# A change to a kernel

A Trainium2 kernel in raw Bass. Each change is traced through the code before it is run; then its result is given, and at the end why.

## The inputs

From the reference program:

~~~python
D_MODEL = 1024
BATCH = 1
SEQ = 512
DEPTH = 2
DEC_BATCH = 1
DEC_SEQ = 256
PAST_LEN = 128
HEAD_DIM = 64
N_ATT_HEADS = 8
N_KV_HEADS = 2
ATT_WIDTH = N_ATT_HEADS * HEAD_DIM
KV_WIDTH = N_KV_HEADS * HEAD_DIM
WINDOW = 128
BLOCK = 128
ROT_DIM = HEAD_DIM // 4
ROPE_THETA = 500000.0
MLSTM_WIDTH = D_MODEL - ATT_WIDTH
N_MLSTM_HEADS = 4
MLSTM_HEAD_DIM = MLSTM_WIDTH // N_MLSTM_HEADS
CHUNK = 128
CONV_WIDTH = 3
MIX_WIDTH = ATT_WIDTH + MLSTM_WIDTH
OFF_AQ = 0
OFF_AK = OFF_AQ + ATT_WIDTH
OFF_AV = OFF_AK + KV_WIDTH
OFF_MQ = OFF_AV + KV_WIDTH
OFF_MK = OFF_MQ + MLSTM_WIDTH
OFF_MV = OFF_MK + MLSTM_WIDTH
OFF_MO = OFF_MV + MLSTM_WIDTH
OFF_G = OFF_MO + MLSTM_WIDTH
N_GATE_COLS = 4 * N_MLSTM_HEADS
IN_WIDTH = OFF_G + N_GATE_COLS
N_MEM = 256
N_X_HEADS = 4
X_HEAD_DIM = D_MODEL // N_X_HEADS
N_EXPERTS = 16
N_GROUPS = 4
EXPERTS_PER_GROUP = N_EXPERTS // N_GROUPS
TOP_K = 2
D_FF_EXPERT = 512
MOE_BLOCK = 128
ALPHA = (2.0 * DEPTH) ** 0.25
BETA = (8.0 * DEPTH) ** -0.25
~~~

The reference program's inputs, by name, type and shape:

~~~text
x_prompt: float32 [1, 512, 1024]
x_sample: float32 [1, 256, 1024]
mem_prompt: float32 [1, 256, 1024]
mem_sample: float32 [1, 256, 1024]
w_in: float32 [2, 1024, 2832]
gate_bias: float32 [2, 16]
conv_w: float32 [2, 3, 1024]
conv_b: float32 [2, 1024]
attn_sink: float32 [2, 8]
attn_norm_g: float32 [2, 512]
mlstm_norm_g: float32 [2, 512]
w_out: float32 [2, 1024, 1024]
ln1_g: float32 [2, 1024]
ln1_b: float32 [2, 1024]
wq_mem: float32 [2, 1024, 1024]
wkv_mem: float32 [2, 1024, 2048]
wo_mem: float32 [2, 1024, 1024]
ln2_g: float32 [2, 1024]
ln2_b: float32 [2, 1024]
router_w: float32 [1024, 16]
router_bias: float32 [16]
w_gate: float32 [2, 16, 1024, 512]
w_up: float32 [2, 16, 1024, 512]
w_down: float32 [2, 16, 512, 1024]
ln3_g: float32 [2, 1024]
ln3_b: float32 [2, 1024]
~~~

## The kernel

This version passes the check below. Parts that the changes do not touch are left out, as marked.

~~~python
from contextlib import ExitStack
from collections import namedtuple
import numpy as np
import concourse.bass as bass
from concourse import mybir
F32 = mybir.dt.float32
F32R = mybir.dt.float32r
I32 = mybir.dt.int32
U32 = mybir.dt.uint32
ALU = mybir.AluOpType
ACT = mybir.ActivationFunctionType
AX = mybir.AxisListType
P = 128
DEPTH = 2
D = 1024
# ... lines 16 to 18 left out
NC = T // P
CHUNKS = tuple(n // P for n in SEQS)
BASE = (0, CHUNKS[0])
SEQ_OF = tuple(s for s in range(2) for _ in range(CHUNKS[s]))
# ... lines 23 to 26 left out
ATT = NH * HD
# ... lines 28 to 40 left out
NE = 16
# ... lines 42 to 44 left out
BLOCKS = (2 * T - NE) // P + NE
# ... lines 46 to 53 left out
C_ID, C_STRICT, C_ONES, C_MASK = 0, 128, 256, 384
# ... lines 55 to 160 left out
NSPREAD = 3
# ... lines 162 to 280 left out
def build_program(nc, x_prompt, x_sample, memory, w_kvg, w_in, gate_bias, conv_w, conv_b, attn_sink,
# ... lines 282 to 288 left out
    with ExitStack() as ctx:
        def sb(name, cols, dt=F32):
            return ctx.enter_context(nc.sbuf_tensor(name, [P, cols], dt))
        def sem(name):
            s = ctx.enter_context(nc.semaphore(name))
            return s
# ... lines 295 to 301 left out
        x_t, x_parts = sb_both("x", NC * D)
# ... lines 303 to 306 left out
        y_t, y_parts = sb_both("mixed", NC * D)
# ... lines 308 to 312 left out
        gmix = sb("mixer_norm_gains", D)
# ... lines 314 to 322 left out
        st = sb("small", 120)
        block_tokens = sb("block_tokens", ID_COLS)
        ident = cst[:, C_ID:C_ID + P]
# ... lines 326 to 380 left out
        lng = z[:, 0:D]
        lnb = z[:, D:2 * D]
# ... lines 383 to 407 left out
        gw = y_t[:, NC * D - ATT:NC * D - ATT + 2 * NC]
        y_ids = y_t[:, NC * D - ATT + 2 * NC:NC * D - ATT + 4 * NC].bitcast(I32)
        tokens = rrow[:, 0:NC * ID_COLS].rearrange("p (c n) -> p c n", c=NC)
        early = [mix[:, 12800:13824], z[:, 2048:3072], y_t[:, 3584:4608], y_t[:, 4608:5632], xb]
# ... lines 412 to 417 stand in the diff
        pick = [y_t[:, 2560 + c * P:2560 + c * P + P] for c in range(NC)]
        first_x = y_t[:, 3584:4608]
        slot_numbers = y_t[:, 3328:3456]
        def late(c):
            return mix[:, (c - NSPREAD) * D:(c - NSPREAD) * D + D]
        gathered = [sem(f"outputs_gathered{i}") for i in range(len(early))]
        gathered_late = {c: sem(f"late_outputs_gathered{c}") for c in range(NSPREAD, NC)}
        def gathers_into(layer, i):
            n = len(early)
            return 16 * (layer * len(range(i % n, len(early_rows), n)) + i // n + 1)
# ... lines 428 to 440 left out
        combined = sem("lower_outputs_combined")
        zeros_stored = sem("zeros_stored")
        out_stored = sem("out_stored")
# ... lines 444 to 472 left out
        mask_ready = sem("expert_mask_ready")
        tokens_loaded = sem("token_numbers_loaded")
        slots_ready = sem("slots_ready")
        ids_ready = sem("block_experts_ready")
# ... lines 477 to 482 stand in the diff
        x_left_ready = sem("last_chunk_left_half_ready")
        scattered = sem("slots_scattered")
        x_saved = sem("x_rows_saved")
        mem_hi = sem("memory_high_part_ready")
# ... lines 487 to 489 left out
        ln_gained = sem("layer_output_times_gain")
        ln_scaled = sem("layer_output_scaled")
        x_out = sem("layer_output_ready")
        experts = [ExpertSems(*(sem(f"{name}_{layer}") for name in ExpertSems._fields)) for layer in range(DEPTH)]
# ... lines 494 to 499 left out
        def bank_of(key):
            return banks[TILES[now[0]][key][0]]
# ... lines 502 to 523 left out
        with nc.Block() as block:
            @block.sync
            def _(sp):
# ... lines 527 to 541 left out
                for l in range(DEPTH):
                    now[0] = l
                    moe = experts[l]
                    for name, _ in UNITS[SLOTS:]:
# ... lines 546 to 561 left out
                        if name in ZERO_FILLS and l == 0:
# ... lines 563 to 568 left out
                            b0 = n * ZERO_FILLS.index(name)
# ... lines 570 to 596 left out
                    if l < DEPTH - 1:
                        sp.dma_start(kvg_raw, by_k(w_kvg[l + 1])).then_inc(kvg_loaded, 16)
                    sp.wait_ge(ids_ready, 1 * l + 1)
                    n_blocks = sp.value_load(r_nbi[0:1, 0:1], min_val=NE, max_val=BLOCKS)
                    with sp.Fori(1, n_blocks) as b:
# ... lines 602 to 614 left out
                    if l < DEPTH - 1:
                        now[0] = l + 1
                        sp.wait_ge(moe.g_filled, n_blocks + 1)
                        load_half(sp, l + 1, "q0")
                        sp.wait_ge(moe.u_filled, n_blocks + 1)
                        load_half(sp, l + 1, "q1")
                        for c in range(NC):
                            sp.wait_ge(x_out, 6 * l + c + 1)
                            sp.dma_start(x_home[c * P:(c + 1) * P, :], x[:, c, :]).then_inc(x_kept, 16)
                            if c == 2:
                                sp.wait_ge(moe.y_filled, 2 * n_blocks + 1)
                                load_half(sp, l + 1, "mk0")
                        now[0] = l
# ... lines 628 to 635 stand in the diff
                    now[0] = l
                    moe = experts[l]
                    tile_filled(pool, ("kvg", NC - 1))
                    nc.gpsimd.memset(va[:, :, :, MD:MD + 1], 1.0).then_inc(ones_made, 1)
# ... lines 640 to 668 left out
                    n_blocks = pool.value_load(r_nbi[0:1, 0:1], min_val=NE, max_val=BLOCKS)
                    load_tokens(slice(1, 2))
                    pool.wait_ge(x_saved, 96 * l + 16 * NC)
                    def next_block(b, at):
                        pool.wait_ge(moe.ids_loaded, 16 * b + 16)
                        pool.sem_inc(moe.gather_turn, 1)
                        gather_block()
                        pool.wait_ge(moe.x_loaded, 16 * b + 16)
                        pool.sem_inc(moe.gather_turn, 1)
                        load_tokens(at)
                    for c in range(NC):
                        if c:
                            pool.wait_ge(moe.xT_filled, 2 * c + 2)
                        next_block(c, slice(c + 2, c + 3))
# ... lines 683 to 685 left out
                    with pool.Fori(NC, n_blocks - 1) as b:
# ... lines 687 to 693 left out
                    pool.wait_ge(moe.y_stored, 32 * n_blocks)
                    pool.sem_inc(moe.all_stored, 1)
                    pool.wait_ge(moe.all_stored, 1)
                    for i, (c, a) in enumerate(early_rows):
                        if i >= len(early):
                            pool.wait_ge(combined, 9 * l + i - len(early) + 1)
                        ids = (y_ids, r_stored_ids)[a]
                        gather_outputs(early[i % len(early)], ids[:, c:c + 1], gathered[i % len(early)])
                    pool.wait_ge(moe.y_stored, 32 * n_blocks + 32)
                    pool.sem_inc(moe.all_stored, 1)
                    pool.wait_ge(moe.all_stored, 2)
                    for c in range(NSPREAD, NC):
                        gather_outputs(late(c), y_ids[:, NC + c:NC + c + 1], gathered_late[c])
                    if l == DEPTH - 1:
                        pool.wait_ge(ln_rows_loaded[2], 32 * l + 32)
                        for c in range(NC - 1):
                            pool.wait_ge(ln_scaled, c + 1)
                            nc.gpsimd.tensor_tensor(x[:, c, :], x[:, c, :], lnb, ALU.add).then_inc(x_out, 1)
            @block.scalar
            def _(act):
                for l in range(DEPTH):
# ... lines 715 to 725 left out
                    def rstd(out, var, n, scale, eps):
                        step(nc.scalar.activation(out, var, ACT.Ln, bias=eps, scale=scale))
                        return nc.scalar.activation(out, out, ACT.Exp, scale=-0.5)
                    def drain_copy(key, out, cols, parts=P):
                        tile_filled(act, key)
                        nc.scalar.activation(out, bank_of(key)[0:parts, 0:cols], ACT.Copy).then_inc(drain_sem(key), 1)
                        tile_drained(act, key)
                    act.preload_act_table_set("natural_log_exp_and_others")
                    def load_rows(layer):
                        for dst, src in ((gbias[:, :], gate_bias), (sink[:, :], attn_sink), (gmix[:, 0:ATT], attn_norm_g),
                                         (gmix[:, ATT:D], mlstm_norm_g)):
                            act.dma_start(dst, src[layer].partition_broadcast(P)).then_inc(rows_loaded, 16)
                    def drain_q(c):
                        tile_filled(act, ("q", c))
                        nc.scalar.activation(y[:, c, 0:ATT].rearrange("p (j t d) -> p t j d", j=GRP, t=NKV),
                                             bank_of(("q", c))[:, :].rearrange("p (t j d) -> p t j d", j=GRP, t=NKV),
                                             ACT.Copy).then_inc(drain_sem(("q", c)), 1)
                        tile_drained(act, ("q", c))
                    def high(key, out, n=4):
                        tile_filled(act, key)
                        nc.scalar.activation(out, bank_of(key)[:, :].rearrange("p (k t) -> p k t", k=n), ACT.Copy).then_inc(turned, 1)
# ... lines 747 to 749 left out
                    def split(name):
                        if name == "kvg":
                            act.wait_ge(kvg_loaded, 16 * now[0] + 16)
                            nc.scalar.activation(kvg_hi, kvg_raw, ACT.Copy).then_inc(w_hi, 1)
                        elif name == "wx3":
                            act.wait_ge(w3_loaded, 32 * now[0] + 32)
                            step(nc.scalar.activation(w3_hi[:, 0:5, :], w3_raw[0], ACT.Copy))
                            nc.scalar.activation(w3_hi[:, 5:8, :], w3_raw[1], ACT.Copy).then_inc(w_hi, 1)
                        else:
                            act.wait_ge(unit_loaded[slot_of(name)], loads_of(name))
                            nc.scalar.activation(half_hi(name), half_raw(name), ACT.Copy).then_inc(w_hi, 1)
# ... lines 761 to 763 left out
                    else:
                        act.wait_ge(x_out, 6 * l)
# ... lines 766 to 785 left out
                    nc.scalar.activation(rows[:, 1, 512:T], bank_of(("gs",))[0:8, 256:512], ACT.Copy).then_inc(drain_sem(("gs",)), 1)
# ... lines 787 to 793 left out
                    for c in range(NC):
                        key = ("qt", c)
                        tile_filled(act, key)
                        nc.scalar.activation(qT[:, :, c * P:(c + 1) * P],
                                             bank_of(key)[:, :].rearrange("p (j t) -> p j t", j=GRP), ACT.Copy).then_inc(drain_sem(key), 1)
                        tile_drained(act, key)
                    act.wait_ge(z_ready, 2 * l + 1)
                    nc.scalar.activation(rows[:, 5, :], rows[:, 5, :], ACT.Exp, scale=-1.0).then_inc(z_ready, 1)
                    act.wait_ge(z_ready, 2 * l + 2)
                    def stream_tile(key):
                        if key[0] == "cv":
# ... lines 805 to 812 left out
                            nc.scalar.activation(esc[:, 0:n], esc[:, 0:n], ACT.Exp, scale=-1.0).then_inc(cv_exp, 1)
                            own(cv_exp)
                        elif key[0] == "v":
                            _, c, h = key
                            tile_filled(act, key)
                            nc.scalar.activation(va[:, c, 2 * h:2 * h + 2, 0:MD],
                                                 bank_of(key)[:, 0:HALF_UNIT].rearrange("p (h d) -> p h d", h=2),
                                                 ACT.Copy).then_inc(drain_sem(key), 1)
                            tile_drained(act, key)
                        else:
                            _, c, h = key
                            o_ = y[:, c, ATT + HALF_UNIT * h:ATT + HALF_UNIT * (h + 1)]
                            act.wait_ge(o_ready, 12 * l + STREAM.index(key) - 27)
                            step(nc.scalar.activation(o_, o_, ACT.Exp, scale=-1.0))
                            step(nc.scalar.activation(o_, o_, ACT.Ln, bias=one))
                            nc.scalar.activation(o_, o_, ACT.Exp, scale=-1.0).then_inc(o_sig, 1)
# ... lines 829 to 836 left out
                    for i in range(13):
                        w = slot_tiles(i)
                        if i:
                            n = keys_of(GROUP_ORDER[i - 1][0])[1] * P
                            for j in range(GRP):
                                key = ("pt", i - 1, j)
                                tile_filled(act, key)
                                nc.scalar.activation(ptb[:, j, 0:n], bank_of(key)[:, 0:n], ACT.Copy).then_inc(drain_sem(key), 1)
# ... lines 845 to 860 left out
                    def drain_turned(key, c, h):
                        tile_filled(act, key)
                        nc.scalar.activation(xT[:, 4 * h:4 * h + 4, c * P:(c + 1) * P],
                                             bank_of(key)[:, :].rearrange("p (k t) -> p k t", k=4), ACT.Copy).then_inc(drain_sem(key), 1)
                        tile_drained(act, key)
                    pairs = []
                    for g in range(10):
                        if g < 8:
                            h, s = ML_GROUPS[g]
                            n = CHUNKS[s]
                            for d in range(2):
                                key = ("rb", g, d)
                                tile_filled(act, key)
                                nc.scalar.activation(rbc[:, d, 0:n * P], bank_of(key)[:, 0:n * P], ACT.Copy).then_inc(drain_sem(key), 1)
# ... lines 875 to 877 left out
                            for sc in range(n):
                                for d in range(2):
# ... lines 880 to 885 left out
                                    nc.scalar.activation(dec[:, len(pairs) % 2, d, 0:(hi - lo) * P], rbc[:, d, lo * P:hi * P], ACT.Exp,
                                                         scale=-1.0, bias=zn[:, col:col + 1]).then_inc(d_exp, 1)
# ... lines 888 to 903 left out
                    def load_ln(i, g_, b_):
                        act.dma_start(lng, g_[l].partition_broadcast(P)).then_inc(ln_rows_loaded[i], 16)
                        act.dma_start(lnb, b_[l].partition_broadcast(P)).then_inc(ln_rows_loaded[i], 16)
# ... lines 907 to 918 left out
                    for h in range(2):
                        nc.scalar.activation(memT_hi[:, 4 * h:4 * h + 4, :], mem_raw[:, 4 * h:4 * h + 4, :], ACT.Copy).then_inc(mem_hi, 1)
# ... lines 921 to 928 left out
                    for q in range(8):
# ... lines 930 to 933 left out
                        for key in QUARTERS[q]:
                            if key[0] == "km":
                                drain_copy(key, km[:, key[1], :], 512)
                            else:
                                tile_filled(act, key)
                                nc.scalar.activation(vm[:, 2 * key[2]:2 * key[2] + 2, 256 * key[1]:256 * key[1] + 256],
                                                     bank_of(key)[:, :].rearrange("p (m n) -> p m n", m=2), ACT.Copy).then_inc(drain_sem(key), 1)
# ... lines 941 to 949 left out
                    def drain_qx(j, s):
                        key = ("qx", j, s)
                        tile_filled(act, key)
                        if s == 0:
                            nc.scalar.activation(qx_seq[0][:, j, :, :], bank_of(key)[:, :].rearrange("p (g t) -> p g t", g=2),
                                                 ACT.Copy).then_inc(drain_sem(key), 1)
                        else:
                            nc.scalar.activation(qx_seq[1][:, j, :], bank_of(key)[:, 0:256], ACT.Copy).then_inc(drain_sem(key), 1)
# ... lines 958 to 970 left out
                    for i in range(12):
# ... lines 972 to 985 left out
                        if i:
# ... lines 987 to 993 left out
                            nc.scalar.activation(xpt[:, 2 * hp:2 * hp + 2, :, (c % 2) * P:(c % 2 + 1) * P],
                                                 bank_of(key)[:, :].rearrange("p (h m t) -> p h m t", h=2, m=MC),
                                                 ACT.Copy).then_inc(drain_sem(key), 1)
# ... lines 997 to 1009 left out
                    nc.scalar.activation(xpt[:, 2 * hp:2 * hp + 2, :, P:2 * P],
                                         bank_of(key)[:, :].rearrange("p (h m t) -> p h m t", h=2, m=MC),
                                         ACT.Copy).then_inc(drain_sem(key), 1)
# ... lines 1013 to 1015 left out
                    def split_part(i, signal, blocks):
                        raw, _, hi = expert_part(i)
                        act.wait_ge(signal, 16 * blocks)
                        nc.scalar.activation(hi, raw, ACT.Copy).then_inc(moe.high_ready, 1)
                    for key in ROUTER_ORDER:
# ... lines 1021 to 1024 left out
                        elif key[0] == "rl":
                            c0, n = ROUTER_PARTS[key[1]]
                            tile_filled(act, key)
                            nc.scalar.activation(r_s[:, c0 * NE:(c0 + n) * NE], bank_of(key)[:, 0:n * NE], ACT.Exp,
                                                 scale=-1.0).then_inc(drain_sem(key), 1)
# ... lines 1030 to 1039 left out
                    if l < DEPTH - 1:
# ... lines 1041 to 1046 left out
                    def block_xT():
                        for h in range(2):
                            nc.scalar.activation(xbT_hi[:, 4 * h:4 * h + 4, :], banks[h][:, :].rearrange("p (k t) -> p k t", k=4),
                                                 ACT.Copy).then_inc(moe.xT_high_ready, 1)
# ... lines 1051 to 1054 left out
                    n_blocks = act.value_load(r_nbi[0:1, 0:1], min_val=NE, max_val=BLOCKS)
                    act.sem_inc(moe.g_ready, 1)
                    act.sem_inc(moe.yl_ready, 1)
                    act.sem_inc(moe.y_stored, 32)
                    by_block = slots_y.rearrange("(b p) d -> b p d", p=P)
                    def expert_block(b, last):
                        y_at = last_yb if last else yb
# ... lines 1062 to 1065 left out
                        nc.scalar.activation(hbT[:, 0:2, :], banks[4][:, 0:256].rearrange("p (k t) -> p k t", k=2), ACT.Copy).then_inc(moe.hTl_ready, 1)
# ... lines 1067 to 1070 left out
                        nc.scalar.activation(hbT[:, 2:4, :], banks[3][:, 256:512].rearrange("p (k t) -> p k t", k=2), ACT.Copy).then_inc(moe.hT_ready, 1)
                        if last:
                            act.wait_ge(spread_turned, l + 1)
                            nc.scalar.activation(spread_t[:, :], banks[0][:, 0:NSPREAD * P], ACT.Copy).then_inc(spread_ready, 1)
                        if not last:
                            split_part(0, moe.ga_loaded, b + 2)
                        elif l < DEPTH - 1:
# ... lines 1078 to 1082 left out
                        nc.scalar.activation(y_at[:, 0:512], banks[5][:, :], ACT.Copy).then_inc(moe.yl_ready, 1)
                        act.wait_ge(moe.yl_ready, b + 2)
# ... lines 1085 to 1089 left out
                        else:
                            act.wait_ge(moe.y_filled, 2 * b + 3)
                            nc.scalar.activation(y_at[:, 512:D], banks[6][:, :], ACT.Copy).then_inc(moe.yr_ready, 1)
                        act.wait_ge(moe.yr_ready, b + 2)
                        act.dma_start(by_block[b, :, 512:D], y_at[:, 512:D]).then_inc(moe.y_stored, 16)
                        if last and l < DEPTH - 1:
# ... lines 1096 to 1098 left out
                    with act.Fori(0, n_blocks - 1) as b:
                        expert_block(b, False)
                    expert_block(n_blocks - 1, True)
                    act.preload_act_table_set("natural_log_exp_and_others")
                    for c in range(NC + 2):
                        if l < DEPTH - 1 and 1 <= c <= NC:
                            now[0] = l + 1
                            for h in range(2):
                                high_x(("xn", c - 1, h), c - 1, h)
                            now[0] = l
# ... lines 1109 to 1117 stand in the diff
                                drain_q(c - 2)
                            if c == NC - 1:
                                split("mk0")
                            now[0] = l
            @block.vector
            def _(dve):
                for l in range(DEPTH):
# ... lines 1125 to 1221 left out
                    def scans(src_a, src_b, op0, op1, out):
                        for lo, n in ((0, 512), (512, 256)):
                            w = slice(lo, lo + n)
                            v.tensor_tensor_scan(r[2][:, w], src_a[:, w], src_b[:, w], 0.0, op0, op1)
                            back = slice(lo + n - 1, lo - 1 if lo else None, -1)
# ... lines 1227 to 1234 left out
                    def tile_finish(i):
                        key = STREAM[i]
                        if key[0] == "cv":
                            _, j, s = key
                            n, lo = SEQS[s], BASE[s] * P
# ... lines 1240 to 1249 left out
                    def stream_tile(key):
# ... lines 1251 to 1266 left out
                        if key[0] == "o":
# ... lines 1268 to 1272 left out
                            dve.sem_inc(o_ready, 1)
# ... lines 1274 to 1575 left out
                    dve.sem_inc(moe.low_ready, 3)
                    dve.sem_inc(moe.h_done, 1)
                    dve.sem_inc(moe.yr_ready, 1)
# ... lines 1579 to 1589 left out
                    step(v.bn_stats(stats[:, 6:12], x[:, 5, 512:D]))
                    v.bn_aggr(st[:, 42:44], stats).then_inc(ln_var, 1)
                    own(ln_var)
                    for h in range(2):
                        xh, w = x[:, 5, 512 * h:512 * h + 512], slice(512 * h, 512 * h + 512)
# ... lines 1595 to 1597 left out
                        v.scalar_tensor_tensor(out=xh, in0=xh, scalar=st[:, 43:44], in1=lnb[:, w], op0=ALU.mult,
# ... lines 1599 to 1646 left out
                    for a, s_ in ((0, sa), (1, sb_)):
                        step(v.tensor_tensor(by_chunk(r_t1, NC), by_chunk(r_slot, NC), s_.unsqueeze(2).broadcast_to([P, NC, NE]), ALU.is_equal))
                        step(v.tensor_tensor(r_t1, r_t1, r_w, ALU.mult))
                        step(v.tensor_reduce(gw[:, a * NC:(a + 1) * NC], by_chunk(r_t1, NC), AX.X, ALU.add))
# ... lines 1651 to 1653 left out
                    step(v.scalar_tensor_tensor(out=r_gw_stored, in0=r_last_slot, scalar=0.0, in1=gw[:, NC:2 * NC],
# ... lines 1655 to 1658 left out
                    for c in range(NSPREAD):
                        v.tensor_scalar(spread_rows[c], slot_numbers, r_last_slot[:, c:c + 1], gw[:, NC + c:NC + c + 1],
                                        ALU.is_equal, ALU.mult).then_inc(spread_made, 1)
                    for c in range(NSPREAD, NC):
                        v.tensor_scalar(late_scale[c], ident, gw[:, NC + c:NC + c + 1], None, ALU.mult).then_inc(spread_made, 1)
                    n_blocks = dve.value_load(r_nbi[0:1, 0:1], min_val=NE, max_val=BLOCKS)
                    if l < DEPTH - 1:
# ... lines 1666 to 1668 left out
                    def add_stored(i):
                        c, a = early_rows[i]
                        w = (gw, r_gw_stored)[a][:, c:c + 1]
                        dve.wait_ge(gathered[i % len(early)], gathers_into(l, i))
                        v.scalar_tensor_tensor(out=x[:, c, :], in0=early[i % len(early)], scalar=w, in1=x[:, c, :],
                                               op0=ALU.mult, op1=ALU.add).then_inc(combined, 1)
                        dve.wait_ge(combined, 9 * l + i + 1)
                    def expert_block(b, last):
# ... lines 1677 to 1682 left out
                            low_block_xT(b + 1)
                            low_part(0, 4 * b + 5)
                            low_part(1, 4 * b + 6)
                        else:
# ... lines 1687 to 1692 stand in the diff
                            now[0] = l
                        if not last:
                            dve.wait_ge(moe.y_stored, 32 * b + 32)
                            dve.wait_ge(moe.y_filled, 2 * b + 3)
                            v.tensor_copy(yb[:, 512:D], banks[6][:, :]).then_inc(moe.yr_ready, 1)
                            low_part(2, 4 * b + 7)
                            low_part(3, 4 * b + 8)
                    with dve.Fori(0, n_blocks - 1) as b:
                        expert_block(b, False)
                    expert_block(n_blocks - 1, True)
                    dve.wait_ge(ln_rows_loaded[2], 32 * l + 32)
                    def combine(c):
                        xc = x[:, c, :]
                        if l == DEPTH - 1:
                            if c >= 2:
                                dve.wait_ge(ln_scaled, c - 1)
                            o = 40 + 2 * (c % 2)
                            stats = st[:, 70:82]
                            for h in range(2):
                                tile_filled(dve, ("sq", c, h))
                                step(v.bn_stats(stats[:, 6 * h:6 * h + 6], bank_of(("sq", c, h))[:, :]))
# ... lines 1714 to 1716 left out
                        if c < NSPREAD:
# ... lines 1718 to 1720 left out
                                tile_filled(dve, ("sp", c, h))
                                v.tensor_tensor(xh, xh, bank_of(("sp", c, h))[:, :], ALU.add).then_inc(drain_sem(("sp", c, h)), 1)
                            for h in range(2):
                                tile_drained(dve, ("sp", c, h))
                            now[0] = l
                        else:
                            dve.wait_ge(gathered_late[c], l * 16 + 16)
                            step(v.scalar_tensor_tensor(out=xc, in0=late(c), scalar=gw[:, NC + c:NC + c + 1],
# ... lines 1729 to 1734 left out
                    def gain_summed(c):
                        o = 40 + 2 * (c % 2)
                        for h in range(2):
                            v.scalar_tensor_tensor(out=x[:, c, 512 * h:512 * h + 512], in0=bank_of(("sq", c, h))[:, :],
# ... lines 1739 to 1744 stand in the diff
                        xc, o = x[:, c, :], 40 + 2 * (c % 2)
                        dve.wait_ge(ln_rstd, 18 * l + 12 + c + 1)
                        v.scalar_tensor_tensor(out=xc, in0=xc, scalar=st[:, o + 1:o + 2], in1=lnb,
                                               op0=ALU.mult, op1=ALU.add).then_inc(x_out, 1)
# ... lines 1749 to 1753 left out
                    if l < DEPTH - 1:
                        for c in range(NC):
# ... lines 1756 to 1764 left out
                            if c + 1 >= NSPREAD and c + 1 < NC:
                                add_stored(c + 4)
# ... lines 1767 to 1772 left out
                        now[0] = l + 1
                        low_weights("mk0")
                        now[0] = l
                    else:
# ... lines 1777 to 1787 stand in the diff
                    now[0] = l
                    moe = experts[l]
                    def take(key):
                        b, use = TILES[now[0]][key]
                        if use:
                            pe.wait_ge(drained[b], use)
                        return banks[b]
                    def done(ins, key):
                        ins.then_inc(filled[TILES[now[0]][key][0]], 1)
                    def unit_ready(name):
                        pe.wait_ge(w_lo, len(SPLITS) * l + SPLITS[name] + 1)
                    def spread_last(name, c):
                        pe.wait_ge(spread_ready, l)
                        for h in range(2):
# ... lines 1802 to 1818 stand in the diff
                                ins = pe.matmul(ps, lhs[i](k), rhs[j](k), start=k == 0 and a == 0, stop=k == ks - 1 and a == 2)
                        return ins
                    def by_token(c, lo):
                        return lambda k: x_hi[:, k, c * P:(c + 1) * P], lo
                    def columns(name, at=0, n=HALF_UNIT):
                        hi, lo = half_hi(name), half_lo(name)
                        return lambda k: hi[:, k, at:at + n], lambda k: lo[:, k, at:at + n]
                    def turn4(key, source):
                        ps = take(key)
                        for k in range(4):
                            ins = pe.transpose(ps[:, k * P:(k + 1) * P], source(k), ident)
                        done(ins, key)
                    def product(key, n, lhs, rhs, ks=KD):
                        ps = take(key)
                        for k in range(ks):
                            ins = pe.matmul(ps[:, 0:n], lhs(k), rhs(k), start=(k == 0), stop=(k == ks - 1))
                        done(ins, key)
                    def turn_x(c):
                        if l:
                            pe.wait_ge(x_out, 6 * l - 6 + c + 1)
# ... lines 1839 to 1842 left out
                    def first_products(c, part):
                        tokens_of = by_token(c, lambda k: x_lo[:, c, k, :])
                        if part == "kvg":
# ... lines 1846 to 1849 left out
                            ps = take(key)
                            done(three(ps[:, 0:KVG], tokens_of, (lambda k: kvg_hi[:, k, :], lambda k: kvg_lo[:, k, :])), key)
                        else:
                            key = ("q", c)
                            ps = take(key)
# ... lines 1855 to 1857 left out
                            done(three(ps[:, HALF_UNIT:512], tokens_of, columns("q1")), key)
# ... lines 1859 to 1872 left out
                    for name, g in (("gi", 0), ("gf", 1)):
                        ps = take((name,))
                        for c in range(4):
                            ins = pe.transpose(ps[0:8, c * P:(c + 1) * P], gate_cols(c, g), ident)
                        done(ins, (name,))
                    ps = take(("gs",))
                    for g in range(2):
                        for c in (4, 5):
                            o = g * 256 + (c - 4) * P
                            ins = pe.transpose(ps[0:8, o:o + P], gate_cols(c, g), ident)
                    done(ins, ("gs",))
                    pe.wait_ge(k_roped, 1 * l + 1)
                    for name, cs in (("kt0", range(0, 4)), ("kt1", range(4, 6))):
                        ps = take((name,))
                        for c in cs:
                            o = (c - cs[0]) * P
                            ins = pe.transpose(ps[:, o:o + P], kv[:, c, 0:P], ident)
                        done(ins, (name,))
# ... lines 1891 to 1894 left out
                    ps = take(("cw",))
                    done(pe.transpose(ps[:, 0:32], z[0:32, 0:P], ident[0:32, 0:32]), ("cw",))
                    def turn_gates():
                        pe.wait_ge(z_ready, 2 * l + 2)
                        ps = take(("zt",))
                        for a, row in ((0, 4), (1, 5)):
                            for c in range(NC):
                                o = a * 48 + c * 8
                                ins = pe.transpose(ps[:, o:o + 8], rows[:, row, c * P:(c + 1) * P], ident[0:8, 0:8])
                        done(ins, ("zt",))
                    def stream_tile(key):
                        ps = take(key)
                        if key[0] == "cv":
# ... lines 1908 to 1910 left out
                            lo, n, c0 = BASE[s] * P, SEQS[s], BASE[s]
# ... lines 1912 to 1914 left out
                            done(three(out, columns(name, j % 2 * P, P), tokens_of), key)
                        else:
# ... lines 1917 to 1919 left out
                            done(three(ps[:, 0:HALF_UNIT], by_token(c, lambda k: x_lo[:, c, k, :]), columns(name)), key)
                    tile_drained(pe, ("qt", NC - 1))
                    tile_drained(pe, ("kt1",))
                    for i in range(13):
                        w = slot_tiles(i)
                        def turn_probs(j):
# ... lines 1926 to 1928 left out
                            ps = take(key)
                            for k in range(nb):
                                ins = pe.transpose(ps[:, k * P:(k + 1) * P], probs[:, j, k * P:(k + 1) * P], ident)
                            done(ins, key)
                        if i < 12:
                            c, n = GROUP_ORDER[i]
                            k0, nb, _ = keys_of(c)
                            hp = slice(n * HD, (n + 1) * HD)
                            for j in range(GRP):
                                key = ("sc", i, j)
                                ps = take(key)
# ... lines 1940 to 1989 left out
                            tile_drained(pe, ("st", gg, n - 1))
# ... lines 1991 to 1999 left out
                    for key in OUT_ORDER:
                        if key[0] == "yt":
                            c = key[1]
                            pe.wait_ge(y_ml, 8 * l + (7 if SEQ_OF[c] == 0 else 8))
# ... lines 2004 to 2126 left out
                    for key in ROUTER_ORDER:
# ... lines 2128 to 2139 left out
                        elif key[0] == "b0":
                            if key[1][0] == 0:
                                first_ps = take(("b0", 0)), take(("b0", 1))
                            for c in key[1]:
                                pe.wait_ge(picks_ready, 6 * l + c + 1)
                                for h in range(2):
                                    ins = pe.matmul(first_ps[h][:, :], pick[c], x[:, c, 512 * h:512 * h + 512],
                                                    start=c == 0, stop=c == NC - 1)
                                    if c == NC - 1:
                                        done(ins, ("b0", h))
                        elif key[0] == "rp":
                            take(("rl", 0))
                            for c in key[1]:
                                logits(0, c)
                        elif key[0] == "rl":
                            c0, n = ROUTER_PARTS[key[1]]
                            if key[1]:
                                take(key)
                            for c in range(c0 if key[1] else 2, c0 + n):
                                ins = logits(key[1], c)
                            done(ins, key)
                        else:
# ... lines 2162 to 2164 left out
                            ps = take(key)
# ... lines 2166 to 2179 left out
                            done(ins, key)
# ... lines 2181 to 2183 left out
                    def turn_block(source):
                        for h in range(2):
                            if source is first_x:
                                tile_drained(pe, ("b0", h))
                            for k in range(4):
                                q = 4 * h + k
                                ins = pe.transpose(banks[h][:, k * P:(k + 1) * P], source[:, q * P:(q + 1) * P], ident)
# ... lines 2191 to 2193 left out
                    n_blocks = pe.value_load(r_nbi[0:1, 0:1], min_val=NE, max_val=BLOCKS)
                    pe.sem_inc(moe.g_filled, 1)
                    pe.sem_inc(moe.u_filled, 1)
                    pe.sem_inc(moe.y_filled, 1)
                    parts = [expert_part(i) for i in range(6)]
                    def expert_block(b, last):
                        pe.wait_ge(moe.xT_ready, b + 1)
                        if last:
                            pe.wait_ge(spread_made, 6 * l + 6)
                            for c in range(NSPREAD):
                                ins = pe.transpose(banks[0][:, c * P:c * P + P], spread_rows[c], ident)
                            ins.then_inc(spread_turned, 1)
# ... lines 2206 to 2224 left out
                        for k in range(2):
                            ins = pe.transpose(banks[4][:, k * P:(k + 1) * P], hb[:, k * P:(k + 1) * P], ident)
# ... lines 2227 to 2231 left out
                        for k in range(2, 4):
                            ins = pe.transpose(banks[3][:, k * P:(k + 1) * P], hb[:, k * P:(k + 1) * P], ident)
                        ins.then_inc(moe.hT_filled, 1)
                        pe.wait_ge(moe.yl_ready, b + 1)
                        pe.wait_ge(moe.yr_ready, b + 1)
# ... lines 2237 to 2245 left out
                    with pe.Fori(0, n_blocks - 1) as b:
                        expert_block(b, False)
                    expert_block(n_blocks - 1, True)
                    if l < DEPTH - 1:
                        pe.wait_ge(moe.yl_ready, n_blocks + 1)
                        pe.wait_ge(moe.yr_ready, n_blocks + 1)
                    else:
                        for c in range(NC):
                            sum_up(c)
# ... lines 2255 to 2261 stand in the diff
def by_partition(w, n):
    lead, rows, cols = w.shape[:-2], w.shape[-2], w.shape[-1]
    w = w.reshape(-1, rows // P, P, cols // n, n).transpose(0, 3, 2, 1, 4)
    return np.ascontiguousarray(w.reshape(lead + (() if cols == n else (cols // n,)) + (P, rows // P * n)))
# ... lines 2266 to 2279 left out
def kernel(**inputs):
# ... lines 2281 to 2291 left out
    outs = [nc.dram_tensor(f"out_{i}", [1, n, D], F32, kind="ExternalOutput").ap() for i, n in enumerate(SEQS)]
# ... lines 2293 to 2295 left out
~~~

## The check

Each version is built for the chip and then run in the instruction-level simulator with its race detector on. The run must end, and the outputs must be finite and agree with the reference within bounds. A version can fail by a data race, a semaphore race, a deadlock, NaN or inf, wrong values, a read of memory that it has not written, or a refusal by the build. The simulator fills memory that was never written with NaN and refuses most reads of bytes that still belong to an earlier tile. The race detector takes semaphore waits and drains, with what follows from them, as order. Queue order serves between TensorE's matmuls and transposes, except in the row-tile case below; on another engine it does not order a compute instruction's write after an earlier compute instruction's read, whatever the distance. It also counts as data races, when nothing orders them, two engines on one PSUM bank and 32-partition quadrant, reads included; two matmuls from different row tiles of one tiling mode into one bank and quadrant; and two Pool instructions in which different Q7 cores both read or both write the same 16 partitions, the cores being counted from each operand's start partition. A wait on an engine's compute instruction covers its earlier compute instructions. Most reads of SBUF or PSUM bytes last written under another tensor's name are refused, padding included.

## Change 1, to the kernel above

~~~diff
--- before.py
+++ after.py
@@ -412,6 +412,7 @@
         early_rows = [(0, 0), (0, 1), (1, 0), (1, 1), (2, 0), (2, 1), (3, 0), (4, 0), (5, 0)]
         spread_rows = [y_t[:, 2560 + c * P:2560 + c * P + P] for c in range(NSPREAD)]
         late_scale = {c: y_t[:, 2560 + c * P:2560 + c * P + P] for c in range(NSPREAD, NC)}
+        early_scale = {c: spread_rows[c - NSPREAD] for c in range(NSPREAD, NC)}
         last_yb = mix[:, M_CONV:M_CONV + D]
         spread_t = mix[:, M_CONV + D:M_CONV + D + NSPREAD * P]
         spread = [spread_t[:, c * P:c * P + P] for c in range(NSPREAD)]
@@ -477,6 +478,7 @@
         x_scaled = sem("x_scaled")
         spread_made = sem("spread_rows_made")
         spread_turned = sem("spread_rows_turned")
+        early_scaled = sem("early_scales_made")
         spread_ready = sem("spread_ready")
         numbers_loaded = sem("slot_numbers_loaded")
         picks_ready = sem("first_block_picks_ready")
@@ -628,8 +630,11 @@
                     if l == DEPTH - 1:
                         for c in range(NC):
                             out = (y_prompt, y_sample)[SEQ_OF[c]]
-                            sp.wait_ge(x_out, 6 * l + c + 1)
-                            sp.dma_start(out[0].rearrange("(c p) d -> c p d", p=P)[c - BASE[SEQ_OF[c]]], x[:, c, :]).then_inc(out_stored, 16)
+                            rows_out = out[0].rearrange("(c p) d -> c p d", p=P)[c - BASE[SEQ_OF[c]]]
+                            for h in range(2 if c == NC - 1 else 1):
+                                w = slice(512 * h, 512 * h + 512) if c == NC - 1 else slice(0, D)
+                                sp.wait_ge(x_out, 6 * l + c + h + 1)
+                                sp.dma_start(rows_out[:, w], x[:, c, w]).then_inc(out_stored, 16)
             @block.gpsimd
             def _(pool):
                 for l in range(DEPTH):
@@ -1109,9 +1114,11 @@
                         if c < NC:
                             ln_scale(12 + c)
                             if l == DEPTH - 1:
-                                act.wait_ge(ln_gained, c + 1)
                                 o = 40 + 2 * (c % 2)
-                                nc.scalar.activation(x[:, c, :], x[:, c, :], ACT.Copy, scale=st[:, o + 1:o + 2]).then_inc(ln_scaled, 1)
+                                for h in range(2 if c == NC - 1 else 1):
+                                    w = slice(512 * h, 512 * h + 512) if c == NC - 1 else slice(0, D)
+                                    act.wait_ge(ln_gained, c + h + 1)
+                                    nc.scalar.activation(x[:, c, w], x[:, c, w], ACT.Copy, scale=st[:, o + 1:o + 2]).then_inc(ln_scaled, 1)
                         if l < DEPTH - 1:
                             now[0] = l + 1
                             if c >= 2:
@@ -1687,6 +1694,10 @@
                             now[0] = l + 1
                             if l < DEPTH - 1:
                                 low_weights("q0")
+                            if l == DEPTH - 1:
+                                dve.wait_ge(spread_turned, l + 1)
+                                for c in range(NSPREAD, NC):
+                                    v.tensor_scalar(early_scale[c], ident, gw[:, c:c + 1], None, ALU.mult).then_inc(early_scaled, 1)
                             dve.wait_ge(x_scaled, 6 * l + 6)
                             for i in range(6):
                                 add_stored(i)
@@ -1739,6 +1750,8 @@
                                                    scalar=st[:, o:o + 1], in1=lng[:, 512 * h:512 * h + 512],
                                                    op0=ALU.subtract, op1=ALU.mult).then_inc(drain_sem(("sq", c, h)), 1)
                         tile_drained(dve, ("sq", c, 0))
+                        if c == NC - 1:
+                            dve.sem_inc(ln_gained, 1)
                         tile_drained(dve, ("sq", c, 1))
                         dve.sem_inc(ln_gained, 1)
                     def shift(c):
@@ -1777,11 +1790,11 @@
                         for c in range(NC):
                             combine(c)
                             gain_summed(c)
-                            if c < NSPREAD:
-                                add_stored(6 + c)
-                        dve.wait_ge(ln_scaled, NC)
                         dve.wait_ge(x_out, 6 * l + NC - 1)
-                        v.tensor_tensor(x[:, NC - 1, :], x[:, NC - 1, :], lnb, ALU.add).then_inc(x_out, 1)
+                        for h in range(2):
+                            w = slice(512 * h, 512 * h + 512)
+                            dve.wait_ge(ln_scaled, NC + h)
+                            v.tensor_tensor(x[:, NC - 1, w], x[:, NC - 1, w], lnb[:, w], ALU.add).then_inc(x_out, 1)
             @block.tensor
             def _(pe):
                 for l in range(DEPTH):
@@ -1802,17 +1815,25 @@
                             ps = take((name, c, h))
                             done(pe.matmul(ps[:, :], spread[c], last_yb[:, 512 * h:512 * h + 512], start=True, stop=True), (name, c, h))
                     def sum_up(c):
-                        pe.wait_ge(combined, 9 * l + (2 * c + 2 if c < NSPREAD else c + 4))
+                        pe.wait_ge(combined, 9 * l + min(2 * c + 2, 6))
                         pe.wait_ge(spread_ready, l + 1)
-                        pick_, rows_ = (spread[c], last_yb) if c < NSPREAD else (late_scale[c], late(c))
+                        if c >= NSPREAD:
+                            i = early_rows.index((c, 0))
+                            pe.wait_ge(early_scaled, c - NSPREAD + 1)
+                            pe.wait_ge(gathered[i % len(early)], gathers_into(l, i))
                         for h in range(2):
-                            pe.matmul(take(("sq", c, h))[:, :], ident, x[:, c, 512 * h:512 * h + 512], start=True, stop=False)
+                            w = slice(512 * h, 512 * h + 512)
+                            ps = take(("sq", c, h))
+                            pe.matmul(ps[:, :], ident, x[:, c, w], start=True, stop=False)
                             if c >= NSPREAD:
+                                pe.matmul(ps[:, :], early_scale[c], early[i % len(early)][:, w], start=False, stop=False)
                                 pe.wait_ge(gathered_late[c], 16 * l + 16)
-                            if c == 0:
-                                pe.wait_ge((moe.yl_ready, moe.yr_ready)[h], n_blocks + 1)
-                            done(pe.matmul(bank_of(("sq", c, h))[:, :], pick_, rows_[:, 512 * h:512 * h + 512],
-                                           start=False, stop=True), ("sq", c, h))
+                                ins = pe.matmul(ps[:, :], late_scale[c], late(c)[:, w], start=False, stop=True)
+                            else:
+                                if c == 0:
+                                    pe.wait_ge((moe.yl_ready, moe.yr_ready)[h], n_blocks + 1)
+                                ins = pe.matmul(ps[:, :], spread[c], last_yb[:, w], start=False, stop=True)
+                            done(ins, ("sq", c, h))
                     def three(ps, lhs, rhs, ks=KD):
                         for k in range(ks):
                             for a, (i, j) in enumerate(((0, 0), (0, 1), (1, 0))):
@@ -2255,7 +2276,7 @@
         with nc.Block() as end:
             @end.sync
             def _(sp):
-                sp.wait_ge(out_stored, 16 * NC)
+                sp.wait_ge(out_stored, 16 * NC + 16)
 _INS = ["x_prompt", "x_sample", "memory", "w_kvg", "w_in", "gate_bias", "conv_w", "conv_b", "attn_sink",
         "attn_norm_g", "mlstm_norm_g", "w_out", "ln1_g", "ln1_b", "wq_mem", "wkv_mem", "wo_mem", "ln2_g", "ln2_b",
         "router_w", "router_bias", "w_gate", "w_up", "w_down", "ln3_g", "ln3_b"]
~~~

### Trace

1. Hunks in order.
- 412: `early_scale[c] = spread_rows[c - NSPREAD]`, c = 3..5, naming y_t columns 2560..2943.
- 477: new semaphore `early_scaled`.
- 628: SP's last-layer store of chunk 5 becomes two 512-column stores; `x_out` and `out_stored` counts.
- 1109: ACT's scaling of chunk 5 in halves; `ln_gained`, `ln_scaled`.
- 1687: DVE, last layer only, writes `early_scale` from `ident` and `gw[:, c:c+1]`.
- 1739: one extra `ln_gained` increment at c = 5.
- 1777: `add_stored(6 + c)` removed from the last layer; final add in halves.
- 1802: `sum_up` for c >= 3 runs three matmuls into its bank, the new one reading `early_scale` and `early`.
- 2255: the end wait becomes `16 * NC + 16`.

2. Space and overlap in y_t. NC = 6, D = 1024, P = 128, ATT = 512. `spread_rows` are 2560, 2688 and 2816, ending at 2944. `late_scale` is 2944..3327, `slot_numbers` 3328..3455, early[2] 3584..4607, early[3] 4608..5631, and `gw` starts at 5632. Of the views listed here, the new name overlaps only `spread_rows` (and the older `pick` views of the same columns). No buffer is added.

3. Does the write of `early_scale` destroy spread rows still needed? Their printed reader is `pe.transpose(banks[0][...], spread_rows[c], ident)`, three of them, the last with `.then_inc(spread_turned, 1)`. DVE first does `dve.wait_ge(spread_turned, l + 1)`, that is 2 in layer 1, with one increment per layer. That wait covers the earlier transposes, since the Trainium skill's TensorE page has matmuls, which include transposes, complete in program order. The old DVE writes are ordered too: PE waited `spread_made >= 12` before transposing. After this, `sum_up` uses `spread[c]`, which lies in mix rather than y_t.

4. Can that wait deadlock? PE's transposes stand at the top of the last block, after `xT_ready` and `spread_made`. `spread_made` is issued by DVE before its block loop. The last block's `xT_ready` comes through `low_block_xT(b + 1)`, called in the preceding trip. The preceding PE blocks need `yl_ready` and `yr_ready` from preceding trips. Nothing printed makes PE reach the transposes only after DVE's new lines. ACT's wait on the same semaphore only reads it. No cycle.

5. Operand legality: `v.tensor_scalar(early_scale[c], ident, gw[:, c:c+1], None, ALU.mult)` has the form of the `late_scale` line, all in SBUF and starting at partition 0. `gw[:, c]` is the a = 0 weight, exactly what `add_stored` takes for (c, 0). As stationary operand, a diagonal is its own transpose, so the product scales each token's row.

6. Does PE read completed scales? It waits `early_scaled >= c - 2`: 1, 2, 3 for c = 3, 4, 5. DVE makes three increments, in that order, only in layer 1, so absolute counts are right.

7. Gathered rows. `early_rows.index((3, 0))` = 6, (4,0) = 7, (5,0) = 8; modulo 5 these are early[1], early[2], early[3]. For i = 6, `range(1, 9, 5)` has 2 members, so the count is 16 * (2 + 1 + 1) = 64; i = 7 and 8 also give 64. Each buffer receives two gathers per layer: 32 after layer 0, 48, then 64. Could mixed completions meet 64 early? Pool issues gather 6 only after `combined >= 11`, when add_stored(1) has waited for 48 and read the old rows. For 7 and 8 it waits 12 and 13. Thus gathers into one buffer do not overlap, and 64 is full landing.

8. Does removal of three `add_stored` calls starve a waiter? `combined` enters layer 1 at 9 (six calls in the last expert block of layer 0 plus add_stored(6), (7), (8) at c = 2, 3, 4) and ends at 15. Pool's largest wait is 9 + 4 = 13. `sum_up` waits 11, 13, 15, 15, 15, 15. All can be met. The removed DVE waits on `gathered` reappear on PE.

9. Is x complete for PE? For c = 0, 11 means rows 0 and 1 are added; c = 1 needs 13, c = 2 needs 15. For c = 3..5 nothing is added into x now, but x must be scaled. DVE passed `x_scaled >= 6 * l + 6` before any add, and PE's wait for 15 inherits that. Later `gain_summed` overwrites x only after combine has waited for the sq tiles, whose last matmul follows the ident matmul reading x.

10. PSUM in `sum_up`. For c = 3: ident with start=True, early with neither flag, late with start=False, stop=True, and then one `done`. Under the skill's PSUM page the first clears the bank's bits and sets its own, and the next two accumulate over the same 512 columns, one bank. `take` is called once per tile, and the two halves do not interleave. Could chunk 3 now reach a bank earlier than an expert reader releases it? PE has already passed `sum_up(0)`, with `yl_ready` and `yr_ready` at `n_blocks + 1` and `spread_ready >= 2`; the hT copies had to precede the y product. Reuse among sq tiles is held by `pe.wait_ge(drained[b], use)`. The `TILES` table is left out, but it is not altered.

11. Is the DVE–PE–Pool chain free of a cycle? `combine(0)` waits sq(0), whose needs are combined, `spread_ready` and the y halves. sq(3) needs gather 6 and `gathered_late[3]`; Pool issues the first after `combined >= 11` and the second after `combined >= 13`, both behind ACT's stores, none dependent on `combine`. If banks wrap, sq(c) waits for drains of earlier chunks, which DVE performs in order.

12. `ln_gained`: chunks 0..4 give 1..5; chunk 5 gives 6 after `tile_drained(sq,5,0)` and 7 after `tile_drained(sq,5,1)`. ACT waits c + h + 1: 1..5, then 6 and 7. Scaling half 0 while DVE may still write half 1 touches disjoint columns. The scale `st[:, o + 1]` comes from `ln_scale`, whose body is left out; a wait on `ln_gained` still stands between it and the scaling, as before.

13. `ln_scaled`: chunks 0..4 give 1..5, halves give 6 and 7. `combine` waits at most 4, Pool at most 5, DVE 6 + h = 6 and 7. Each final add reads only its scaled half.

14. `x_out`: layer 0 leaves 6, Pool brings it to 11, and DVE waits `6 * l + NC - 1` = 11 before adding, so two engines' increments cannot be confused. DVE then gives 12 and 13. SP waits 7..11 and then 6 + 5 + h + 1 = 12, 13. Layer-1 readers such as `turn_x` and `act.wait_ge(x_out, 6 * l)` need at most 6. The half-0 store reads bytes DVE no longer writes.

15. Stores: five plus two DMAs, 7 * 16 = 112, and the end wait is 96 + 16 = 112. `rows_out[:, w]` and `x[:, c, w]` are both 128 by 512.

16. Precision and dtypes: early[1] lies in z, early[2] and [3] in y_t; z and mixed columns already feed PE with `ident` or `late_scale`. All rows of z 2048..3071 are filled by the gather; the LN rows occupy only 0..2047. Layer 0 never enters `sum_up` and keeps all nine DVE adds.

17. No fault found. The riskiest new access is PE's read of early[1..3] together with scales written over the spread rows; it closes with `pe.wait_ge(gathered[i % len(early)], gathers_into(l, i))` at 64 and `dve.wait_ge(spread_turned, l + 1)` before the overwrite. What remains is unseen: the semaphore total after one addition and the left-out combine lines. A pass is forecast.

Verdict before the run: it passes the check (chance of passing: 88 in 100).

### Result

The version passed the check. It also gave the right result on a Trainium2 chip.

## Why change 1 passed

A near version failed with a data race:

~~~text
RaceCondition: Single-core race (core 0)
READ(x) without proper synchronization with prior op WRITE(x) which is DVE instruction #2102, but this READ is only synchronized with DVE instructions through #2101. The current op is SDMA packets on HWDGE queue of SP (qSPDynamicHW) engines 0,1,2,3,4,5,6,7,8,9,10,11,12,13,14,15 (#324 on engine 0).
Prior Instruction I-9136 : DVE TensorTensor wait:S[layer_output_scaled]>=7 out=[dt.float32@x_set+5632:[[6144, 128], [1, 512]]] in=[dt.float32@x_set+5632:[[6144, 128], [1, 512]], dt.float32@scratch_set+1536:[[3080, 128], [1, 512]]] op=AluOpType.add  update:S[layer_output_ready]++1
[cut]
~~~

From that version to this one:

~~~diff
--- before.py
+++ after.py
@@ -631,6 +631,9 @@
                         for c in range(NC):
                             out = (y_prompt, y_sample)[SEQ_OF[c]]
-                            sp.wait_ge(x_out, 6 * l + c + 1)
-                            sp.dma_start(out[0].rearrange("(c p) d -> c p d", p=P)[c - BASE[SEQ_OF[c]]], x[:, c, :]).then_inc(out_stored, 16)
+                            rows_out = out[0].rearrange("(c p) d -> c p d", p=P)[c - BASE[SEQ_OF[c]]]
+                            for h in range(2 if c == NC - 1 else 1):
+                                w = slice(512 * h, 512 * h + 512) if c == NC - 1 else slice(0, D)
+                                sp.wait_ge(x_out, 6 * l + c + h + 1)
+                                sp.dma_start(rows_out[:, w], x[:, c, w]).then_inc(out_stored, 16)
             @block.gpsimd
             def _(pool):
@@ -2274,5 +2277,5 @@
             @end.sync
             def _(sp):
-                sp.wait_ge(out_stored, 16 * NC)
+                sp.wait_ge(out_stored, 16 * NC + 16)
 _INS = ["x_prompt", "x_sample", "memory", "w_kvg", "w_in", "gate_bias", "conv_w", "conv_b", "attn_sink",
         "attn_norm_g", "mlstm_norm_g", "w_out", "ln1_g", "ln1_b", "wq_mem", "wkv_mem", "wo_mem", "ln2_g", "ln2_b",
~~~

The easiest place to break is the meaning of `x_out` for the last chunk. Before the change one `v.tensor_tensor` added `lnb` to all of chunk 5 and brought `x_out` from 11 to 12, so 12 meant the whole chunk. The change makes two adds, giving 12 after columns 0..511 and 13 after 512..1023.

What keeps it right is `sp.wait_ge(x_out, 6 * l + c + h + 1)`, which is 12 and 13, each followed by a store of only `x[:, c, w]`.

The near version kept `sp.wait_ge(x_out, 6 * l + c + 1)`, which stops at 12, and stored `x[:, c, :]`. Its message fits: the prior write is the add at `x_set+5632`, which is 5 * 1024 + 512, the right half. That add waits `layer_output_scaled` >= 7, which is `NC + h` at h = 1. The SP DMA is synchronized through DVE #2101, likely the left-half add, while the right half is #2102.

The deciding rule comes from the code's counts and the message: a wait covers the increments up to its value, and 12 says nothing of the second add. The Trainium skill's DMA page agrees that the semaphore wait is made by the issuing sequencer before dispatch. The near version on a chip: not run.

The trace in hindsight. The forecast was right. Step 14 decided it: Pool ends at 11, DVE gives 12 and 13, SP waits "12, 13", and the half-0 store reads bytes no longer written. Recounted, these hold, as do the 64 of step 7, the 11, 13, 15 of step 8, the 6 and 7 of steps 12 and 13, and the 112 of step 15.

Step 17 named PE's reads of `early` as riskiest rather than the split store, but step 14 had closed that risk.

Step 4 rested on the unprinted body of `low_block_xT`, step 9 on the unprinted increments of `x_scaled`, step 10 on `TILES`, step 12 on `ln_scale`; the pass in the simulator supports them there. The correct chip result concerns the final version only.

To carry over. When one producing instruction is split into two that each increment the same semaphore, recount every wait on it and check that each consumer's bytes are covered by the value it waits for. A whole-chunk DMA behind the first half's count races with the second half's write.
